# A change to a kernel

A Trainium2 kernel in raw Bass. Each change is traced through the code before it is run; then its result is given, and at the end why.

## The inputs

From the reference program:

~~~python
D_MODEL = 1024
BATCH = 1
SEQ = 128
DEPTH = 1
DEC_BATCH = 1
DEC_SEQ = 512
PAST_LEN = 256
GRID_W = 64
D_MIX = D_MODEL
D_RWKV = D_MIX // 2
D_CONV = D_MIX - D_RWKV
HEAD_DIM = 64
N_RWKV_HEADS = D_RWKV // HEAD_DIM
CONV_WIDTH = 31
LORA_W = 64
LORA_A = 64
LORA_G = 128
N_GROUPS = 4
N_EXP_PER_GROUP = 8
N_EXPERTS = N_GROUPS * N_EXP_PER_GROUP
TOP_K = 2
D_EXPERT = 256
N_MOD = 6
RMS_EPS = 1e-6
LN_EPS = 1e-5
GN_EPS = 64e-5
SHIFT_COLS = 3 * D_RWKV + LORA_W + LORA_A
IN_COLS = SHIFT_COLS + LORA_G + 2 * D_CONV
kernel_name = 'hymba_rwkv7_conformer_hmoe_diffusion_step'
~~~

The reference program's inputs, by name, type and shape:

~~~text
x_prompt: float32 [1, 128, 1024]
x_sample: float32 [1, 512, 1024]
state_rwkv: float32 [1, 1, 2, 8, 64, 64]
c: float32 [1, 1024]
c_ctx: float32 [1024]
ada_w: float32 [1, 1024, 6144]
ada_b: float32 [1, 6144]
norm1_g: float32 [1, 1024]
w_in: float32 [1, 1024, 2816]
tshift_mu: float32 [1, 2, 1664]
decay_w0: float32 [1, 2, 512]
decay_lora_b: float32 [1, 2, 64, 512]
iclr_a0: float32 [1, 2, 512]
iclr_lora_b: float32 [1, 2, 64, 512]
key_k: float32 [1, 2, 512]
key_a: float32 [1, 2, 512]
bonus_r_k: float32 [1, 2, 8, 64]
gate_lora_b: float32 [1, 128, 512]
gn_g: float32 [1, 512]
gn_b: float32 [1, 512]
conv_dw_w: float32 [1, 31, 512]
conv_dw_b: float32 [1, 512]
conv_ln_g: float32 [1, 512]
conv_ln_b: float32 [1, 512]
w_out: float32 [1, 1024, 1024]
norm2_g: float32 [1, 1024]
router_group_w: float32 [1, 1024, 4]
router_group_b: float32 [1, 4]
router_expert_w: float32 [1, 1024, 32]
router_expert_b: float32 [1, 32]
expert_w_gate: float32 [1, 32, 1024, 256]
expert_w_up: float32 [1, 32, 1024, 256]
expert_w_down: float32 [1, 32, 256, 1024]
final_norm_g: float32 [1024]
~~~

## The kernel

This version passes the check below. Parts that the changes do not touch are left out, as marked.

~~~python
from contextlib import ExitStack
import concourse.bass as bass
from concourse import mybir
F32 = mybir.dt.float32
I32 = mybir.dt.int32
U32 = mybir.dt.uint32
ALU = mybir.AluOpType
ACT = mybir.ActivationFunctionType
AX_X = mybir.AxisListType.X
P = 128
D = 1024
KD = D // P
TP, TS = 128, 512
T = TP + TS
TILES = T // P
DR = 512
PAIRS = DR // P
C = 64
LORA_COL = 3 * DR
IN_COLS = 2816
CONV_COL = LORA_COL + 256
CW = 31
NEXP, NGRP, EPG, DE = 32, 4, 8, 256
RMS_EPS, LN_EPS, GN_EPS = 1e-6, 1e-5, 64e-5
KAPPA = 0.6065306597126334
ZT = T + 3
ZP, ZS = 1, TP + 2
UT = T + 45
UP, US = 15, TP + 30
CT = T + 15
PAR_ROWS = [("mu", 26), ("w0", 8), ("a0", 8), ("kk", 8), ("ka", 8), ("rk", 8), ("gng", 4), ("gnb", 4),
            ("cb", 4), ("clg", 4), ("clb", 4), ("n1g", 8), ("ab", 16)]
PAR = {}
# ... lines 34 to 37 left out
NPAR = _at
CONSTS = [("ident", 128), ("headones", 128), ("ones", 128), ("gmask", 128), ("scanmask", 512),
          ("before", 128), ("expiota", 32), ("lanes", 8), ("ovi", 24), ("sel", 2)]
COFF = {}
# ... lines 42 to 45 left out
NCONST = _at
class Chain:
    def __init__(self, eng, sem):
        self.eng, self.sem, self.n = eng, sem, 0
    def __call__(self, ins):
        self.n += 1
        ins.then_inc(self.sem, 1)
        self.eng.wait_ge(self.sem, self.n)
    def announce(self, ins, sem, n):
        ins.then_inc(sem, 1)
        self.eng.wait_ge(sem, n)
def build(nc, ins, consts, pos, outs):
    ctx = ExitStack()
    with ctx:
        def sem(name):
            return ctx.enter_context(nc.semaphore(name))
        def dram(name, shape, dt=F32):
            return nc.dram_tensor(name, shape, dt, kind="Internal").ap()
        ARENA = 53200
        arena = ctx.enter_context(nc.sbuf_tensor("arena", [P, ARENA], F32))
        psum = [ctx.enter_context(nc.psum_tensor(f"bank{i}", [P, 512], F32)) for i in range(8)]
        def view(off, *shape):
            n = 1
            for s in shape:
                n *= s
            v = arena[:, off:off + n]
            if len(shape) == 2:
                v = v.rearrange("p (a b) -> p a b", b=shape[1])
            if len(shape) == 3:
                v = v.rearrange("p (a b c) -> p a b c", b=shape[1], c=shape[2])
            return v
        class Region:
            def __init__(self, start, end=ARENA):
                self.at, self.end = start, end
            def take(self, *shape):
                n = 1
                for s in shape:
                    n *= s
                off = self.at
                self.at += n
                assert self.at <= self.end, (self.at, self.end)
                return view(off, *shape)
# ... lines 88 to 95 left out
        def const(name):
            return cst[:, COFF[name]:COFF[name] + dict(CONSTS)[name]]
        ident, headones, ones = const("ident"), const("headones"), const("ones")
# ... lines 99 to 106 left out
        GC = 16
        COLS = GC * C
# ... lines 109 to 111 left out
        VP = regr.take(C + COLS)
        unit_at = regr.at
        BK = regr.take(GC, 2 * C)
        EI = SG
        KN = CS
        inva, invb = regr.take(COLS), regr.take(COLS)
        UL = inva.rearrange("p (s t) -> p s t", t=32)
        WI, WTMP = (x.rearrange("p (s j) -> p s j", j=16) for x in (invb[:, 0:512], invb[:, 512:1024]))
        WB = invb.rearrange("p (n q j) -> p n q j", q=2, j=16)
        TA = Y1 = inva.rearrange("p (n t) -> p n t", t=32)
        def unit_set():
            return regr.take(GC, 2 * C), regr.take(GC, P), regr.take(GC, P), regr.take(2 * GC, 2 * C)
        set0 = unit_set()
        unit_end = regr.at
        PC = [regr.take(GC) for _ in range(2)]
        chain_at = regr.at
        ST = regr.take(2, 8, C)
        XS = regr.take(2 * 8 * C)
        SL = XS.rearrange("p (a b) -> p a b", b=P)
        SP_ = regr.take(8, C)
# ... lines 132 to 137 left out
        AR, BKT, SAV, GM = ([set0[k], set1[k]] for k in range(4))
        S0 = zlora[:, 0:8 * C].rearrange("p (a b) -> p a b", b=C)
        NADA, NWIN = 3, 5
# ... lines 141 to 162 left out
        EGU_FROM = [16 * len(range(b, 22, NWIN)) for b in range(NWIN)]
# ... lines 164 to 182 left out
        def tok_src(i):
            return ins["x_prompt"][0] if i == 0 else ins["x_sample"][0, (i - 1) * P:i * P, :]
        ZTILES = [("lora", 12)]
# ... lines 186 to 188 left out
        NZ = len(ZTILES)
        ZDONE = {tile: n + 1 for n, (_, tile) in enumerate(ZTILES)}
        HALF = T // 2
        def ada_load(m):
            sp = nc.sync
            if m >= NADA:
                sp.wait_ge(s_adamm, m - NADA + 1)
            sp.dma_start(adaw[:, m % NADA], ins["ada_w"][m]).then_inc(s_adaw[m % NADA], 16)
            if m >= 4:
                if m == 4:
                    sp.wait_ge(s_xT, TILES)
                if m >= 6:
                    sp.wait_ge(s_modblk, m - 5)
                sp.dma_start(adab[0:2, m % 2],
                             ins["ada_b"][0:1, m * 512:(m + 1) * 512].broadcast_to([2, 512])).then_inc(s_adab[m % 2], 16)
        def win_tile(n):
            nc.sync.dma_start(wring[:, n % NWIN].rearrange("p k c -> p (k c)"), ins["w_in"][ZTILES[n][1]]
                              ).then_inc(s_win[n % NWIN], 16)
# ... lines 207 to 230 left out
        def ada_taken(chain, m):
            act = nc.scalar
            act.wait_ge(s_adamm, m + 1)
            if m >= 2:
                act.wait_ge(s_modT, m - 1)
            chain.announce(nc.scalar.activation(adatmp[:, m % 2], psum[m % 2][:, :], ACT.Copy), s_adatmp, m + 1)
        def conv_pieces(lo, hi):
            return [(UP, lo[:, 0:TP]), (US, lo[:, TP:HALF]), (US + HALF - TP, hi[:, 0:HALF])]
# ... lines 239 to 264 left out
        def act_front():
# ... lines 266 to 287 left out
            act.wait_ge(s_rows, ROWS_ALL)
            nc.scalar.activation(crow[0:16, :], crow[0:16, :], ACT.Silu).then_inc(s_silu, 1)
            def square_sum(i):
                act.wait_ge(s_xt[i], 32 if i else 16)
                if i:
                    act.wait_ge(s_posadd, i)
                chain.announce(nc.scalar.activation(sqr, xt[:, i], ACT.Square, accum_out=small[:, i:i + 1]),
                               s_xstat, i + 1)
                act.wait_ge(s_var, i + 1)
                nc.scalar.activation(small[:, 8 + i:9 + i], small[:, i:i + 1], ACT.Sqrt).then_inc(s_std, 1)
# ... lines 298 to 318 left out
        ROWS_ALL = 16 * 16
        def mod_block(chain, m):
            dve, i = nc.vector, m - 4
            dve.wait_ge(s_modT, m + 1)
            dve.wait_ge(s_adab[m % 2], 16 * (i // 2 + 1))
            if i >= 2:
                dve.wait_ge(s_modst[m % 2], 16 * (i // 2))
            chain.announce(nc.vector.tensor_tensor(modblk[0:2, m % 2], psum[2][0:2, :], adab[0:2, m % 2], ALU.add),
                           s_modblk, i + 1)
# ... lines 328 to 363 left out
            def normed(i):
                x = xt[:, i]
                if i:
                    dve.wait_ge(s_xt[i], 32)
                    chain.announce(nc.vector.tensor_tensor(x, x, post[i - 1], ALU.add), s_posadd, i)
                dve.wait_ge(s_xstat, i + 1)
                chain.announce(nc.vector.tensor_scalar(small[:, i:i + 1], small[:, i:i + 1], 1.0 / D, RMS_EPS,
                                                       ALU.mult, ALU.add), s_var, i + 1)
                dve.wait_ge(s_std, i + 1)
                chain(nc.vector.reciprocal(small[:, 16 + i:17 + i], small[:, 8 + i:9 + i]))
                chain.announce(nc.vector.tensor_scalar(x, x, small[:, 16 + i:17 + i], None, ALU.mult), s_xn, i + 1)
# ... lines 375 to 403 left out
        def pool_front():
            for i in range(8):
                nc.gpsimd.wait_ge(s_modblk, i + 1)
                nc.gpsimd.dma_start(modrows[:, (4 + i) * 512:(5 + i) * 512], modblk[0:2, i % 2]
                                    ).then_inc(s_modst[i % 2], 16)
        def ada_block(m):
            pe = nc.tensor
            pe.wait_ge(s_adaw[m % NADA], 16 * (m // NADA + 1))
            if m >= 2:
                pe.wait_ge(s_adatmp, m - 1)
            w = adaw[:, m % NADA].rearrange("p (k n) -> p k n", k=KD)
            for k in range(KD):
                g = 32 * (k % 4)
                mm = nc.tensor.matmul(psum[m % 2][g:g + 32, :], condP[:, k, :], w[:, k, :], start=(k < 4), stop=(k >= 4))
            mm.then_inc(s_adamm, 1)
# ... lines 419 to 445 left out
        def pe_front():
# ... lines 447 to 451 left out
            nc.tensor.transpose(psum[3][:, NPAR:at], convrow[0:CW * 4, :], ident[0:CW * 4, 0:CW * 4])
            nc.tensor.transpose(psum[3][:, at:at + 16], crow[0:16, :], ident[0:16, 0:16]).then_inc(s_rowsT, 1)
            for i in range(TILES):
                pe.wait_ge(s_xn, i + 1)
# ... lines 456 to 474 left out
        UNITS = [[(d, j, ZS, TS, (j - j0) * TS) for j in (j0, j0 + 1)] for d in range(2) for j0 in (0, 2)]
        UNITS.append([(d, j, ZP, TP, (4 * d + j) * TP) for d in range(2) for j in range(4)])
        NU = len(UNITS)
        def steps(u):
            return 2 if u == NU - 1 else 8
        def step_at(u, i):
            return 8 * u + i
        def chunks(u, i):
            return list(range(i, GC, steps(u)))
        def pcol(name, d, j):
            c = PAR[name] + 4 * d + j
            return par[:, c:c + 1]
        def current(z, seg):
            d, _, off, n, _ = seg
            return z[:, off:off + n][:, ::-1] if d else z[:, off:off + n]
        def previous(z, seg):
            d, _, off, n, _ = seg
            return z[:, off + 1:off + 1 + n][:, ::-1] if d else z[:, off - 1:off - 1 + n]
        def halves(u):
            return [[s for s in UNITS[u] if s[4] // 512 == h] for h in range(2)]
        EARLY = ["shift_r", "shift_k", "shift_v", "lora_w", "lora_a", "square", "scan", "norm", "exp", "kn", "kp"]
        FILL = ["ar", "bk", "gram0", "gram1", "gram2", "gram3", "invload", "bonus", "scale", "turn_bk", "turn_v", "mv"]
        INVERT = ["inv0", "inv1", "inv2", "inv3", "inv4", "invstore", "place", "merge_y", "merge_z"]
        CHAIN = ["X", "T", "S", "Y"]
        ENGINES = ("pe", "act", "dve", "sp", "pool")
        Z_PLACES = [-3.2 + 0.1 * n for n in range(16)] + [-1.40, -1.2, -1.0, -0.73, -0.68, -0.62]
        ADA_PLACES = [-3.2 + 0.1 * n + 0.03 for n in range(8)]
        PLACES = {
# ... lines 503 to 539 left out
        def tap_place(j, k):
            return -2.93 + 0.25 * j + 0.008 * k
# ... lines 542 to 564 left out
        USES = {"lora_w": [("lw0", 0), ("lw1", 1)], "lora_a": [("la0", 2), ("la1", 3)],
# ... lines 566 to 572 left out
        BANK = {use: bank for uses in USES.values() for use, bank in uses}
        FILLED, READ = {}, {}
# ... lines 575 to 578 left out
        def read_count(u, use):
            return READ[u, use]
        s_read = [sem(f"prep_bank_read{b}") for b in range(4)]
        def wait_read(eng, u, use):
            eng.wait_ge(s_read[BANK[use]], read_count(u, use))
        def wait_free(pe, u, use):
            if read_count(u, use) > 1:
                pe.wait_ge(s_read[BANK[use]], read_count(u, use) - 1)
        s_summed = sem("prep_bank_filled")
        def wait_filled(eng, u, use):
            eng.wait_ge(s_summed, FILLED[u, use])
# ... lines 590 to 656 left out
        def act_mix(chain):
            act = nc.scalar
            for ev, u, i in order("act"):
# ... lines 660 to 680 left out
                if ev in ("shift_r", "shift_k", "shift_v"):
# ... lines 682 to 686 left out
                    X = (XR, XK, VP[:, C:])[m]
# ... lines 688 to 777 left out
        def dve_mix(chain):
            dve = nc.vector
            def gc(x):
                return x.rearrange("p (g c) -> p g c", c=C)
            chain(nc.vector.memset(VP[:, 0:C], 0.0))
            chain.announce(nc.vector.memset(E1[:, :, 0:1], 1.0), s_pads, 1)
            for ev, u, i in order("dve"):
# ... lines 785 to 821 left out
                elif ev in ("shift_r", "shift_k", "shift_v"):
                    m = ("shift_r", "shift_k", "shift_v").index(ev)
                    X = (XR, XK, VP[:, C:])[m]
# ... lines 825 to 1001 left out
        def pool_mix(chain):
            pool = nc.gpsimd
            for ev, u, i in order("pool"):
                if ev == "scale":
                    b = u % 2
                    wait_filled(pool, u, "g7")
                    pool.wait_ge(s_bk, u + 1)
                    chain.announce(nc.gpsimd.tensor_tensor(BK, BK, PC[b].unsqueeze(2).broadcast_to([P, GC, 2 * C]),
                                                           ALU.mult), s_bkh, u + 1)
# ... lines 1011 to 1162 left out
        EXPERT = 3 * 2048
        NB = 5
        ebuf = [ARENA - (n + 1) * EXPERT for n in range(NB)]
        regp = Region(wbase, ebuf[NB - 1])
        x2 = regp.take(TILES, D)
        CAP = P // 2
        NHOT = 6
        NPAIR = (NEXP - NHOT) // 2
        NTILE = NHOT + 1 + NPAIR
        SECOND = NHOT + NPAIR
        ROWS = [(0, (0,)), (1, (0,))]
        for m in range(NPAIR):
            ROWS.append((NHOT + 1 + m, (NHOT + m, SECOND + m)))
            if m % 2 and m // 2 < NHOT - 1:
                ROWS.append((m // 2 + 2, (m // 2 + 1,)))
        LOADS = []
        for _tile, _ranks in ROWS:
            LOADS += [k for k in _ranks if k not in LOADS]
        LAST_USE = {k: n for n, (_tile, _ranks) in enumerate(ROWS) for k in _ranks}
        NOV = 20
        NSLOT = NTILE + NOV
        tab = regp.take(NSLOT, 4)
        ovid = regp.take(24)
        eid = regp.take(32)
# ... lines 1187 to 1196 left out
        h2d = dram("tokens_for_experts", [T, D])
# ... lines 1198 to 1210 left out
        HC = [(0, 328), (328, CT)]
        def conv_tokens(i):
            at = 0 if i == 0 else P + 15 + (i - 1) * P
            return slice(at, at + P)
        def sp_out():
# ... lines 1216 to 1224 left out
            sp.dma_start(rw_e, ins["router_expert_w"][0].rearrange("(k p) n -> p k n", p=P)).then_inc(s_rw, 16)
            sp.dma_start(rb[:, 0:4], ins["router_group_b"].broadcast_to([P, 4])).then_inc(s_rw, 16)
            sp.dma_start(rb[:, 4:36], ins["router_expert_b"].broadcast_to([P, 32])).then_inc(s_rw, 16)
            for i in range(TILES):
                sp.dma_start(x2[:, i], tok_src(i)).then_inc(s_x2in, 16)
            for c in range(2):
                for dst, m in ((g1b, 2), (sh2b, 3), (gain2, 4)):
                    sp.dma_start(dst[:, c], modrows[c:c + 1, m * D:(m + 1) * D].broadcast_to([P, D])
                                 ).then_inc(s_modb, 16)
            sp.dma_start(h2, ins["norm2_g"].broadcast_to([P, D])).then_inc(s_modb, 16)
        def experts_load(i):
            sp = nc.sync
# ... lines 1237 to 1322 left out
        def dve_out(chain):
            dve = nc.vector
            def centre(j):
                y = ysum[:, j]
                dve.wait_ge(s_gmean, j + 1)
                for h in range(2):
                    c = slice(h * HALF, (h + 1) * HALF)
                    ins_ = nc.vector.scalar_tensor_tensor(y[:, c], psum[h][:, 0:HALF], -1.0 / 64, y[:, c],
                                                          ALU.mult, ALU.add)
                    if h == 0:
                        chain(ins_)
                chain.announce(ins_, s_gd, j + 1)
# ... lines 1335 to 1375 left out
            dve.wait_ge(s_x2in, 16 * TILES)
            def taken(i):
                dve.wait_ge(s_h2t, i + 1)
                chain.announce(nc.vector.tensor_copy(h2T[:, 4:8], psum[5][:, :].rearrange("p (k t) -> p k t", t=P)),
                             s_h2Td, i + 1)
# ... lines 1381 to 1402 left out
        def act_out(chain):
            act = nc.scalar
            def square(j):
                act.wait_ge(s_gd, j + 1)
                if j >= 2:
                    act.wait_ge(s_gvar, j - 1)
                chain.announce(nc.scalar.activation(sq2[:, j % 2, 0:T], ysum[:, j], ACT.Square), s_gsq, j + 1)
# ... lines 1410 to 1431 left out
            for i in range(TILES):
# ... lines 1433 to 1441 left out
                act.wait_ge(s_h2, i + 1)
                act.dma_start(h2d[i * P:(i + 1) * P, :], h2).then_inc(s_h2st, 16)
                act.wait_ge(s_h2t, i + 1)
                chain.announce(nc.scalar.activation(h2T[:, 0:4], psum[4][:, :].rearrange("p (k t) -> p k t", t=P),
                                                  ACT.Copy), s_h2Ta, i + 1)
        NLANE = 2 * TILES
# ... lines 1448 to 1451 left out
        both, base = routing.take(TILES, 32), routing.take(TILES + 1, 32)
        pick = routing.take(2, TILES, 32)
# ... lines 1454 to 1457 left out
        r_, ob, kk_, big, tl = (routing.take(2, TILES) for _ in range(5))
        aa, cap0, dd, isov, row0 = (routing.take(2, TILES) for _ in range(5))
        nt, inc, ovb = routing.take(32), routing.take(32), routing.take(32)
        key, rank, at_, ce, t32 = (routing.take(32) for _ in range(5))
# ... lines 1462 to 1468 left out
        MISS = 1 << 20
        NG = 4
        regm = Region(zbase, wbase)
        xe, xeT = regm.take(NG, D), regm.take(2, KD, P)
        hid, hidT = regm.take(2, 256), regm.take(2, 2, P)
        eo = regm.take(3, D)
        rtab = regm.take(4)
        OVB = NEXP % NB
        OVSTEP = 8
        rege = Region(zbase, wbase)
        NF = 3
        ya, yb = rege.take(NF, D), rege.take(NF, D)
        g2b, fgain, fsq = rege.take(2, D), rege.take(D), rege.take(D)
        s_edw = [sem(f"expert_down_landed{b}") for b in range(NB)]
        s_rtab = sem("round_table_landed")
        s_ids = sem("experts_by_rank_ready")
        OV_LOADS = len(range(OVB, NEXP, NB))
        OV_GATHERS = len(range(0, NTILE, NG))
        OV_SCATTERS = len(range(0, NTILE - 2, 2))
        s_mx, s_ge, s_oh, s_rank, s_ent = (sem(n) for n in (
            "gate_logits_centred", "gate_exponentials", "experts_picked", "ranks_summed", "slot_entries_ready"))
        s_tinit0, s_tinit, s_scat, s_tab, s_ovst = (sem(n) for n in (
            "slot_blank_ready", "slots_blank", "slots_filled", "slots_read", "overflow_list_ready"))
        s_gat = [sem(f"expert_rows_gathered{b}") for b in range(NG)]
        s_escat = [sem(f"expert_out_scattered{b}") for b in range(2)]
        s_fst = [sem(f"final_stored{b}") for b in range(NF)]
        s_et, s_eTa, s_eTd = (sem(n) for n in (
            "expert_rows_turned", "xeT_low_ready", "xeT_high_ready"))
        s_gu, s_silu2, s_hid, s_ht, s_hT, s_edown, s_eoa, s_eod = (sem(n) for n in (
            "gate_up_summed", "gate_silu_done", "hidden_ready", "hidden_turned", "hiddenT_ready", "down_summed",
            "expert_out_low", "expert_out_high"))
# ... lines 1500 to 1504 left out
        def dve_route(chain):
# ... lines 1506 to 1516 left out
            def first_max(vals, n, out, top, low):
                sh = [P, TILES, n]
                im = iotam[:, 0:n].unsqueeze(1).broadcast_to(sh)
                cand = seq_[:, :, 0:n]
                chain(nc.vector.tensor_reduce(top, vals, AX_X, ALU.max))
                chain(nc.vector.tensor_tensor(cand, vals, top.unsqueeze(2).broadcast_to(sh), ALU.is_ge))
                chain(nc.vector.tensor_tensor(cand, cand, im, ALU.mult))
                chain(nc.vector.tensor_reduce(low, cand, AX_X, ALU.min))
                chain(nc.vector.tensor_tensor(out, im, low.unsqueeze(2).broadcast_to(sh), ALU.is_equal))
# ... lines 1526 to 1553 left out
            w3 = [P, 32, 32]
            chain(nc.vector.scalar_tensor_tensor(key, n_e, 32.0, iotam, ALU.mult, ALU.subtract))
            chain(nc.vector.tensor_tensor(cmp_, key.unsqueeze(1).broadcast_to(w3), key.unsqueeze(2).broadcast_to(w3),
                                          ALU.is_gt))
            chain(nc.vector.tensor_reduce(rank, cmp_, AX_X, ALU.add))
            chain(nc.vector.tensor_scalar(t32, rank, float(SECOND), float(CAP * NSLOT - NPAIR), ALU.is_ge, ALU.mult))
            chain(nc.vector.scalar_tensor_tensor(at_, rank, 1.0, rank, ALU.is_ge, ALU.add))
            chain(nc.vector.tensor_tensor(at_, at_, t32, ALU.add))
            chain(nc.vector.tensor_scalar(ce, rank, float(NHOT), float(P - CAP), ALU.is_lt, ALU.mult))
            chain(nc.vector.tensor_scalar(t32, rank, 1.0, float(P), ALU.is_lt, ALU.mult))
            chain(nc.vector.scalar_tensor_tensor(ce, ce, float(CAP), t32, ALU.add, ALU.add))
            chain(nc.vector.tensor_tensor(t32, n_e, ce, ALU.subtract))
            chain(nc.vector.tensor_scalar(nt, t32, 0.0, None, ALU.is_gt))
            for c in range(1, 5):
                chain(nc.vector.scalar_tensor_tensor(nt, t32, float(P * c), nt, ALU.is_gt, ALU.add))
            chain(nc.vector.tensor_tensor_scan(inc, const("ones")[:, 0:32], nt, 0.0, ALU.mult, ALU.add))
            chain(nc.vector.tensor_tensor(ovb, inc, nt, ALU.subtract))
            four = [P, 2, TILES, 32]
            chain(nc.vector.tensor_tensor(pick, oh, both.unsqueeze(1).broadcast_to(four), ALU.mult))
            chain(nc.vector.tensor_reduce(r_, pick, AX_X, ALU.add))
            for per_expert, per_row in ((at_, aa), (ovb, ob)):
                chain(nc.vector.tensor_tensor(pick, oh, per_expert.unsqueeze(1).unsqueeze(1).broadcast_to(four), ALU.mult))
                chain(nc.vector.tensor_reduce(per_row, pick, AX_X, ALU.add))
            chain(nc.vector.tensor_scalar(big, aa, float(NHOT + 1), float(P - CAP), ALU.is_lt, ALU.mult))
            chain(nc.vector.tensor_scalar(cap0, aa, 1.0, float(P), ALU.is_lt, ALU.mult))
            chain(nc.vector.scalar_tensor_tensor(big, big, float(CAP), cap0, ALU.add, ALU.add))
            chain(nc.vector.tensor_tensor(dd, r_, big, ALU.subtract))
            chain(nc.vector.tensor_scalar(isov, dd, 0.0, None, ALU.is_ge))
            chain(nc.vector.tensor_scalar(kk_, dd, float(P), None, ALU.is_ge))
            for c in range(2, 5):
                chain(nc.vector.scalar_tensor_tensor(kk_, dd, float(P * c), kk_, ALU.is_ge, ALU.add))
            chain(nc.vector.scalar_tensor_tensor(cap0, r_, float(P), cap0, ALU.is_ge, ALU.mult))
            chain(nc.vector.scalar_tensor_tensor(row0, r_, float(NSLOT), aa, ALU.mult, ALU.add))
            chain(nc.vector.scalar_tensor_tensor(row0, cap0, (1.0 - P * NSLOT) / P, row0, ALU.mult, ALU.add))
            chain(nc.vector.scalar_tensor_tensor(tl, dd, float(NSLOT), ob, ALU.mult, ALU.add))
            chain(nc.vector.scalar_tensor_tensor(tl, kk_, 1.0 - P * NSLOT, tl, ALU.mult, ALU.add))
            chain(nc.vector.scalar_tensor_tensor(tl, tl, float(NTILE), row0, ALU.add, ALU.subtract))
            chain(nc.vector.tensor_tensor(tl, tl, isov, ALU.mult))
            chain(nc.vector.tensor_tensor(tl, tl, row0, ALU.add))
            chain(nc.vector.tensor_copy(sloti.bitcast(I32), tl.rearrange("p a b -> p (a b)")))
            tok = const("lanes")[:, 0:TILES]
# ... lines 1595 to 1616 left out
        def act_route(chain):
            act = nc.scalar
            act.wait_ge(s_mx, 1)
            chain.announce(nc.scalar.activation(gexp, gexp, ACT.Exp), s_ge, 1)
            act.wait_ge(s_mx, 2)
            chain.announce(nc.scalar.activation(t3, t3, ACT.Exp), s_ge, 2)
        def pe_route():
            pe = nc.tensor
            pe.wait_ge(s_oh, 1)
            flat = both.rearrange("p i e -> p (i e)")
            nc.tensor.matmul(psum[2][:, 0:160], const("before"), flat, start=True, stop=True)
            nc.tensor.matmul(psum[3][:, 0:160], ones, flat, start=True, stop=True).then_inc(s_rank, 1)
        def pool_route(chain):
            pool = nc.gpsimd
            pool.wait_ge(s_tinit0, 1)
            pool.dma_start(slots.rearrange("(p a) b -> p a b", p=P), initt.bitcast(I32)).then_inc(s_tinit, 16)
            pool.wait_ge(s_wo, TILES)
            pool.wait_ge(s_lg, TILES)
            chain(nc.gpsimd.memset(xe, 0.0))
            pool.wait_ge(s_tinit, 16)
            pool.wait_ge(s_ent, 1)
            for n in range(NLANE):
                pool.indirect_dma_start(out=slots, out_offset=At(ap=sloti[:, n:n + 1].bitcast(U32), axis=0),
                                        in_=ent[:, n, :].bitcast(I32), in_offset=None).then_inc(s_scat, 16)
        def act_table():
            act = nc.scalar
            act.wait_ge(s_scat, 16 * NLANE)
            act.dma_start(tab.bitcast(I32), slots.rearrange("(p a) b -> p a b", p=P)).then_inc(s_tab, 16)
        def gather(pool, n):
            if n >= NG:
                pool.wait_ge(s_et, n - NG + 1)
            pool.indirect_dma_start(out=xe[:, n % NG], out_offset=None, in_=h2d,
                                    in_offset=At(ap=tab[:, ROWS[n][0], 0:1].bitcast(U32), axis=0),
                                    bounds_check=T - 1, oob_is_err=False).then_inc(s_gat[n % NG], 16)
        def scatter(pool, n):
            pool.wait_ge(s_eoa, n + 1)
            pool.wait_ge(s_eod, n + 1)
            pool.indirect_dma_start(out=yexp, out_offset=At(ap=tab[:, ROWS[n][0], 1:2].bitcast(U32), axis=0),
                                    in_=eo[:, n % 2], in_offset=None,
                                    bounds_check=2 * T - 1, oob_is_err=False).then_inc(s_escat[n % 2], 16)
        def pool_experts(chain):
            pool = nc.gpsimd
            pool.wait_ge(s_tab, 16)
            pool.wait_ge(s_h2st, 16 * TILES)
            for n in range(NG - 1):
                gather(pool, n)
            for n in range(NTILE - 2):
                if n + NG - 1 < NTILE:
                    gather(pool, n + NG - 1)
                scatter(pool, n)
        def overflow_rounds(engine):
            engine.wait_ge(s_ovst, 1)
            return engine.value_load(ovid[0:1, 23:24].bitcast(I32), min_val=1, max_val=NOV)
        def slot_column(n):
            return slots.rearrange("(p a) b -> p a b", p=P)[:, bass.ds(n, 1), :]
        def sp_overflow():
# ... lines 1673 to 1676 left out
            with sp.Fori(0, rounds) as i:
                sp.wait_ge(s_edown, i * OVSTEP + free)
                e = sp.value_load(ovid[0:1, bass.ds(i, 1)].bitcast(I32), min_val=0, max_val=NEXP - 1)
                for j, name in enumerate(("expert_w_gate", "expert_w_up", "expert_w_down")):
                    sp.dma_start(view(ebuf[OVB] + 2048 * j, 2048), ins[name][0, bass.ds(e, 1)].rearrange(
                        "o (p c) f -> p (o c f)", p=P)).then_inc(s_edw[OVB] if j == 2 else s_egu[OVB], 16)
            sp.wait_ge(s_escat[0], rounds * 16 + 16 * (OV_SCATTERS + 1))
            sp.wait_ge(s_escat[1], 8 * NTILE)
        def pool_overflow():
            pool = nc.gpsimd
            rounds = overflow_rounds(pool)
            last_token, last_row = pool.to_reg(T - 1), pool.to_reg(2 * T - 1)
            with pool.Fori(0, rounds) as i:
                pool.wait_ge(s_escat[0], i * 16 + 16 * OV_SCATTERS)
                pool.dma_start(rtab.unsqueeze(1).bitcast(I32), slot_column(i + NTILE)).then_inc(s_rtab, 16)
                pool.wait_ge(s_rtab, i * 16 + 16)
                pool.wait_ge(s_et, i * OVSTEP + (NTILE - NG + 1))
                pool.sem_inc(s_ovgo, 1)
                pool.indirect_dma_start(out=xe[:, 0], out_offset=None, in_=h2d,
                                        in_offset=At(ap=rtab[:, 0:1].bitcast(U32), axis=0),
                                        bounds_check=last_token, oob_is_err=False).then_inc(s_gat[0], 16)
                pool.wait_ge(s_eoa, i + (NTILE + 1))
                pool.wait_ge(s_eod, i + (NTILE + 1))
                pool.sem_inc(s_ovgo, 1)
                pool.indirect_dma_start(out=yexp, out_offset=At(ap=rtab[:, 1:2].bitcast(U32), axis=0),
                                        in_=eo[:, 2], in_offset=None,
                                        bounds_check=last_row, oob_is_err=False).then_inc(s_escat[0], 16)
            scatter(pool, NTILE - 2)
            scatter(pool, NTILE - 1)
        def pe_overflow():
            pe = nc.tensor
            with pe.Fori(0, overflow_rounds(pe)) as i:
                pe.wait_ge(s_gat[0], i * 16 + 16 * (OV_GATHERS + 1))
                pe.wait_ge(s_eTa, i + NTILE)
                pe.wait_ge(s_eTd, i + NTILE)
                for c in range(KD):
                    mm = nc.tensor.transpose(psum[c // 4][:, (c % 4) * P:(c % 4 + 1) * P], xe[:, 0, c::KD], ident)
                mm.then_inc(s_et, OVSTEP)
                pe.wait_ge(s_eTa, i + (NTILE + 1))
                pe.wait_ge(s_eTd, i + (NTILE + 1))
                pe.wait_ge(s_egu[OVB], i * 32 + (EGU_FROM[OVB] + 32 * OV_LOADS + 32))
                pe.wait_ge(s_hid, i + NTILE)
                gu, wd = wview(ebuf[OVB])
                for c in range(KD):
                    mm = nc.tensor.matmul(psum[2][:, :], xeT[:, 0, c], gu[:, :, c, :], start=(c == 0), stop=(c == KD - 1))
                mm.then_inc(s_gu, 1)
                pe.wait_ge(s_hid, i + (NTILE + 1))
                pe.wait_ge(s_hT, i + NTILE)
                for c in range(2):
                    mm = nc.tensor.transpose(psum[4][:, c * P:(c + 1) * P], hid[:, 0, c::2], ident)
                mm.then_inc(s_ht, 1)
                pe.wait_ge(s_hT, i + (NTILE + 1))
                pe.wait_ge(s_eoa, i + NTILE)
                pe.wait_ge(s_eod, i + NTILE)
                pe.wait_ge(s_edw[OVB], i * 16 + (16 * OV_LOADS + 16))
                for h in range(2):
                    for c in range(2):
                        mm = nc.tensor.matmul(psum[5 + h][:, :], hidT[:, 0, c], wd[:, c, h * 512:(h + 1) * 512],
                                              start=(c == 0), stop=(c == 1))
                mm.then_inc(s_edown, OVSTEP)
        def act_overflow():
            act = nc.scalar
            with act.Fori(0, overflow_rounds(act)) as i:
                act.wait_ge(s_et, i * OVSTEP + (NTILE + OVSTEP))
                act.wait_ge(s_gu, i + NTILE)
                nc.scalar.activation(xeT[:, 0, 0:4], psum[0][:, :].rearrange("p (k t) -> p k t", t=P),
                                     ACT.Copy).then_inc(s_eTa, 1)
                act.wait_ge(s_gu, i + (NTILE + 1))
                nc.scalar.activation(hid[:, 0], psum[2][:, 0:256], ACT.Silu).then_inc(s_silu2, 1)
                act.wait_ge(s_edown, i * OVSTEP + (NTILE + OVSTEP))
                act.wait_ge(s_rtab, i * 16 + 16)
                act.wait_ge(s_escat[0], i * 16 + 16 * OV_SCATTERS)
                nc.scalar.activation(eo[:, 2, 0:512], psum[5][:, :], ACT.Copy, scale=rtab[:, 2:3]).then_inc(s_eoa, 1)
        def dve_overflow():
            dve = nc.vector
            with dve.Fori(0, overflow_rounds(dve)) as i:
                dve.wait_ge(s_et, i * OVSTEP + (NTILE + OVSTEP))
                dve.wait_ge(s_gu, i + NTILE)
                nc.vector.tensor_copy(xeT[:, 0, 4:8], psum[1][:, :].rearrange("p (k t) -> p k t", t=P)).then_inc(s_eTd, 1)
                dve.wait_ge(s_silu2, i + (NTILE + 1))
                nc.vector.tensor_tensor(hid[:, 0], hid[:, 0], psum[2][:, 256:512], ALU.mult).then_inc(s_hid, 1)
                dve.wait_ge(s_ht, i + (NTILE + 1))
                nc.vector.tensor_copy(hidT[:, 0], psum[4][:, 0:256].rearrange("p (k t) -> p k t", t=P)).then_inc(s_hT, 1)
                dve.wait_ge(s_edown, i * OVSTEP + (NTILE + OVSTEP))
                dve.wait_ge(s_rtab, i * 16 + 16)
                dve.wait_ge(s_escat[0], i * 16 + 16 * OV_SCATTERS)
                nc.vector.tensor_scalar(eo[:, 2, 512:1024], psum[6][:, :], rtab[:, 2:3], None, ALU.mult).then_inc(s_eod, 1)
        def wview(b):
            gu = view(b, 4096).rearrange("p (m c f) -> p m c f", m=2, c=KD)
            return gu, view(b + 4096, 2, D)
        def column_tiles(n):
            ranks = ROWS[n][1]
            w = P // len(ranks)
            return [(slice(w * j, w * j + w), ebuf[LOADS.index(k) % NB]) for j, k in enumerate(ranks)]
        def pe_experts():
            pe = nc.tensor
            def turn(n):
                pe.wait_ge(s_gat[n % NG], 16 * (n // NG + 1))
                if n:
                    pe.wait_ge(s_eTa, n)
                    pe.wait_ge(s_eTd, n)
                for c in range(KD):
                    mm = nc.tensor.transpose(psum[c // 4][:, (c % 4) * P:(c % 4 + 1) * P], xe[:, n % NG, c::KD], ident)
                mm.then_inc(s_et, 1)
            def gate_up(n):
                pe.wait_ge(s_eTa, n + 1)
                pe.wait_ge(s_eTd, n + 1)
                for k in ROWS[n][1]:
                    i = LOADS.index(k)
                    pe.wait_ge(s_egu[i % NB], EGU_FROM[i % NB] + 32 * (i // NB + 1))
                if n >= 2:
                    pe.wait_ge(s_hid, n - 1)
                for c in range(KD):
                    for r, b in column_tiles(n):
# ... lines 1791 to 1794 left out
            def down(n):
                pe.wait_ge(s_hid, n + 1)
                if n:
                    pe.wait_ge(s_hT, n)
                for c in range(2):
                    mm = nc.tensor.transpose(psum[4][:, c * P:(c + 1) * P], hid[:, n % 2, c::2], ident)
                mm.then_inc(s_ht, 1)
                pe.wait_ge(s_hT, n + 1)
                if n:
                    pe.wait_ge(s_eoa, n)
                    pe.wait_ge(s_eod, n)
                for k in ROWS[n][1]:
                    i = LOADS.index(k)
                    pe.wait_ge(s_edw[i % NB], 16 * (i // NB + 1))
                for h in range(2):
                    for c in range(2):
# ... lines 1811 to 1822 left out
        def act_experts(chain):
            act = nc.scalar
            def turned(n):
                act.wait_ge(s_et, n + 1)
                if n >= 2:
                    act.wait_ge(s_gu, n - 1)
                chain.announce(nc.scalar.activation(xeT[:, n % 2, 0:4], psum[0][:, :].rearrange("p (k t) -> p k t", t=P),
                                                  ACT.Copy), s_eTa, n + 1)
            def out(n):
                act.wait_ge(s_edown, n + 1)
                if n >= 2:
                    act.wait_ge(s_escat[n % 2], 16 * (n // 2))
                chain.announce(nc.scalar.activation(eo[:, n % 2, 0:512], psum[5][:, :], ACT.Copy,
                                                  scale=tab[:, ROWS[n][0], 2:3]), s_eoa, n + 1)
# ... lines 1837 to 1844 left out
        def dve_experts(chain):
            dve = nc.vector
            def turned(n):
                dve.wait_ge(s_et, n + 1)
                if n >= 2:
                    dve.wait_ge(s_gu, n - 1)
                chain.announce(nc.vector.tensor_copy(xeT[:, n % 2, 4:8], psum[1][:, :].rearrange("p (k t) -> p k t", t=P)),
                             s_eTd, n + 1)
            def out(n):
                dve.wait_ge(s_edown, n + 1)
                if n >= 2:
                    dve.wait_ge(s_escat[n % 2], 16 * (n // 2))
                chain.announce(nc.vector.tensor_scalar(eo[:, n % 2, 512:1024], psum[6][:, :], tab[:, ROWS[n][0], 2:3], None,
                                                     ALU.mult), s_eod, n + 1)
            dve.wait_ge(s_tab, 16)
            turned(0)
            for n in range(NTILE):
                dve.wait_ge(s_silu2, n + 1)
                chain.announce(nc.vector.tensor_tensor(hid[:, n % 2], hid[:, n % 2], psum[2 + n % 2][:, 256:512],
                                                     ALU.mult), s_hid, n + 1)
# ... lines 1865 to 1870 left out
        def tok_dst(i):
            return outs["y_prompt"][0] if i == 0 else outs["y_sample"][0, (i - 1) * P:i * P, :]
        def sp_end():
            sp = nc.sync
            for c in range(2):
                sp.dma_start(g2b[:, c], modrows[c:c + 1, 5 * D:6 * D].broadcast_to([P, D])).then_inc(s_fg, 16)
            sp.dma_start(fgain, ins["final_norm_g"].rearrange("(o n) -> o n", o=1).broadcast_to([P, D])
                         ).then_inc(s_fg, 16)
            for i in range(TILES):
                if i >= NF:
                    sp.wait_ge(s_fst[i % NF], 16 * (i // NF))
                for k, dst in enumerate((ya, yb)):
                    sp.dma_start(dst[:, i % NF], yexp[k * T + i * P:k * T + (i + 1) * P, :]).then_inc(s_fin_in[i % NF], 16)
# ... lines 1884 to 1886 left out
            def residual(i):
                y = ya[:, i % NF]
                dve.wait_ge(s_ysum, i + 1)
                chain(nc.vector.tensor_tensor(y, y, g2b[:, int(i > 0)], ALU.mult))
                chain.announce(nc.vector.tensor_tensor(x2[:, i], x2[:, i], y, ALU.add), s_xf, i + 1)
# ... lines 1892 to 1903 left out
        def act_end(chain):
            act = nc.scalar
            for i in range(TILES):
                act.wait_ge(s_xf, i + 1)
                chain.announce(nc.scalar.activation(fsq, x2[:, i], ACT.Square, accum_out=small[:, i:i + 1]),
                             s_xstat, 2 * TILES + i + 1)
                act.wait_ge(s_var, 2 * TILES + i + 1)
                chain.announce(nc.scalar.activation(small[:, 8 + i:9 + i], small[:, i:i + 1], ACT.Sqrt), s_std, 2 * TILES + i + 1)
                act.wait_ge(s_fout, i + 1)
                act.dma_start(tok_dst(i), ya[:, i % NF]).then_inc(s_fst[i % NF], 16)
            for b, stored in enumerate(s_fst):
                act.wait_ge(stored, 16 * len(range(b, TILES, NF)))
        def pool_end(chain):
            pool = nc.gpsimd
            for i in range(TILES):
                pool.wait_ge(s_fin_in[i % NF], 32 * (i // NF + 1))
                chain.announce(nc.gpsimd.tensor_tensor(ya[:, i % NF], ya[:, i % NF], yb[:, i % NF], ALU.add),
                               s_ysum, i + 1)
# ... lines 1922 to 1937 left out
        def _(act):
            chain = act_front()
            act_mix(chain)
            act_out(chain)
            act_route(chain)
            act_table()
            act_experts(chain)
            act_overflow()
            act_end(chain)
        @block.vector
        def _(dve):
            chain = dve_front()
            dve_mix(chain)
            dve_out(chain)
            dve_route(chain)
            dve_experts(chain)
            dve_overflow()
            dve_end(chain)
        @block.gpsimd
        def _(pool):
            chain = Chain(nc.gpsimd, g_self)
            pool_front()
            pool_mix(chain)
            pool_route(chain)
            pool_experts(chain)
            pool_overflow()
            pool_end(chain)
        @block.tensor
        def _(pe):
            pe_front()
            pe_mix()
            pe_out()
            pe_route()
            pe_experts()
            pe_overflow()
def _constants():
# ... lines 1974 to 1981 left out
    c["scanmask"] = np.tile((np.arange(512) % C != 0) * 1.0, (P, 1))
    c["before"] = (i[:, None] < i[None]) * 1.0
    c["expiota"] = np.tile(np.arange(NEXP) - 64, (P, 1))
    c["lanes"] = np.tile(i[:, None], (1, 8)) + 128.0 * np.arange(8)[None]
    c["ovi"] = np.tile(np.arange(24), (P, 1))
    c["sel"] = (i[:, None] % 32 == np.arange(2)[None]) * 1.0
    return np.concatenate([c[n] for n, _ in CONSTS], 1).astype(np.float32)
def _positions():
    import numpy as np
    t = np.arange(TS)
    q = D // 4
    f = (1.0 / (np.float32(10000.0) ** (np.arange(q, dtype=np.float32) / np.float32(q)))).astype(np.float32)
    a = (t // 64).astype(np.float32)[:, None] * f
    b = (t % 64).astype(np.float32)[:, None] * f
    return np.concatenate([np.sin(a), np.cos(a), np.sin(b), np.cos(b)], 1).astype(np.float32)
def _by_tile(w, n):
    import numpy as np
    k, c = w.shape
    return np.ascontiguousarray(w.reshape(k // P, P, c // n, n).transpose(2, 1, 0, 3)).reshape(c // n, P, k // P * n)
_INS = ("x_prompt", "x_sample", "state_rwkv", "c", "c_ctx", "ada_w", "ada_b", "norm1_g", "w_in", "tshift_mu",
# ... lines 2002 to 2005 left out
_OUTS = (("y_prompt", (1, TP, D)), ("y_sample", (1, TS, D)), ("new_state", (1, 1, 2, 8, C, C)))
def kernel(**inputs):
# ... lines 2008 to 2016 left out
    aps = {name: nc.dram_tensor(name, a.shape, mybir.dt.from_np(a.dtype), kind="ExternalInput").ap()
           for name, a in arrays.items()}
    outs = {name: nc.dram_tensor(f"out_{name}", shape, F32, kind="ExternalOutput").ap() for name, shape in _OUTS}
# ... lines 2020 to 2023 left out
~~~

## The check

Each version is built for the chip and then run in the instruction-level simulator with its race detector on. The run must end, and the outputs must be finite and agree with the reference within bounds. A version can fail by a data race, a semaphore race, a deadlock, NaN or inf, wrong values, a read of memory that it has not written, or a refusal by the build. The simulator fills memory that was never written with NaN and refuses most reads of bytes that still belong to an earlier tile. The race detector takes semaphore waits and drains, with what follows from them, as order. Queue order serves between TensorE's matmuls and transposes, except in the row-tile case below; on another engine it does not order a compute instruction's write after an earlier compute instruction's read, whatever the distance. It also counts as data races, when nothing orders them, two engines on one PSUM bank and 32-partition quadrant, reads included; two matmuls from different row tiles of one tiling mode into one bank and quadrant; and two Pool instructions in which different Q7 cores both read or both write the same 16 partitions, the cores being counted from each operand's start partition. A wait on an engine's compute instruction covers its earlier compute instructions. Most reads of SBUF or PSUM bytes last written under another tensor's name are refused, padding included.

## Change 1, to the kernel above

~~~diff
--- before.py
+++ after.py
@@ -1167,14 +1167,16 @@
         x2 = regp.take(TILES, D)
         CAP = P // 2
         NHOT = 6
-        NPAIR = (NEXP - NHOT) // 2
-        NTILE = NHOT + 1 + NPAIR
-        SECOND = NHOT + NPAIR
+        NPAIR, NQUAD = 7, 3
+        NTILE = NHOT + 1 + NPAIR + NQUAD
+        SECOND, COLD = NHOT + NPAIR, NHOT + 2 * NPAIR
         ROWS = [(0, (0,)), (1, (0,))]
-        for m in range(NPAIR):
-            ROWS.append((NHOT + 1 + m, (NHOT + m, SECOND + m)))
-            if m % 2 and m // 2 < NHOT - 1:
-                ROWS.append((m // 2 + 2, (m // 2 + 1,)))
+        taken = {"S": 0, "P": 0, "Q": 0}
+        for kind in "PPSPQSSPSPSPPQQ":
+            m = taken[kind]
+            taken[kind] += 1
+            ROWS.append({"S": (2 + m, (1 + m,)), "P": (NHOT + 1 + m, (NHOT + m, SECOND + m)),
+                         "Q": (NHOT + 1 + NPAIR + m, tuple(COLD + m + NQUAD * j for j in range(4)))}[kind])
         LOADS = []
         for _tile, _ranks in ROWS:
             LOADS += [k for k in _ranks if k not in LOADS]
@@ -1557,11 +1559,18 @@
                                           ALU.is_gt))
             chain(nc.vector.tensor_reduce(rank, cmp_, AX_X, ALU.add))
             chain(nc.vector.tensor_scalar(t32, rank, float(SECOND), float(CAP * NSLOT - NPAIR), ALU.is_ge, ALU.mult))
+            for k, step in [(COLD, -CAP * NSLOT)] + [(COLD + NQUAD * j, CAP // 2 * NSLOT - NQUAD) for j in (1, 2, 3)]:
+                chain(nc.vector.tensor_scalar(at_, rank, float(k), float(step), ALU.is_ge, ALU.mult))
+                chain(nc.vector.tensor_tensor(t32, t32, at_, ALU.add))
             chain(nc.vector.scalar_tensor_tensor(at_, rank, 1.0, rank, ALU.is_ge, ALU.add))
             chain(nc.vector.tensor_tensor(at_, at_, t32, ALU.add))
             chain(nc.vector.tensor_scalar(ce, rank, float(NHOT), float(P - CAP), ALU.is_lt, ALU.mult))
             chain(nc.vector.tensor_scalar(t32, rank, 1.0, float(P), ALU.is_lt, ALU.mult))
             chain(nc.vector.scalar_tensor_tensor(ce, ce, float(CAP), t32, ALU.add, ALU.add))
+            chain(nc.vector.tensor_scalar(t32, rank, float(COLD), float(-CAP // 2), ALU.is_ge, ALU.mult))
+            chain(nc.vector.tensor_tensor(ce, ce, t32, ALU.add))
+            chain(nc.vector.scalar_tensor_tensor(at_, ce, float(NSLOT), at_, ALU.mult, ALU.add))
+            chain(nc.vector.tensor_tensor(both, both, ce.unsqueeze(1).broadcast_to(B5), ALU.subtract))
             chain(nc.vector.tensor_tensor(t32, n_e, ce, ALU.subtract))
             chain(nc.vector.tensor_scalar(nt, t32, 0.0, None, ALU.is_gt))
             for c in range(1, 5):
@@ -1570,20 +1579,17 @@
             chain(nc.vector.tensor_tensor(ovb, inc, nt, ALU.subtract))
             four = [P, 2, TILES, 32]
             chain(nc.vector.tensor_tensor(pick, oh, both.unsqueeze(1).broadcast_to(four), ALU.mult))
-            chain(nc.vector.tensor_reduce(r_, pick, AX_X, ALU.add))
+            chain(nc.vector.tensor_reduce(dd, pick, AX_X, ALU.add))
             for per_expert, per_row in ((at_, aa), (ovb, ob)):
                 chain(nc.vector.tensor_tensor(pick, oh, per_expert.unsqueeze(1).unsqueeze(1).broadcast_to(four), ALU.mult))
                 chain(nc.vector.tensor_reduce(per_row, pick, AX_X, ALU.add))
-            chain(nc.vector.tensor_scalar(big, aa, float(NHOT + 1), float(P - CAP), ALU.is_lt, ALU.mult))
-            chain(nc.vector.tensor_scalar(cap0, aa, 1.0, float(P), ALU.is_lt, ALU.mult))
-            chain(nc.vector.scalar_tensor_tensor(big, big, float(CAP), cap0, ALU.add, ALU.add))
-            chain(nc.vector.tensor_tensor(dd, r_, big, ALU.subtract))
+            chain(nc.vector.tensor_scalar(cap0, aa, float(2 * P * NSLOT), float(P), ALU.is_ge, ALU.mult))
             chain(nc.vector.tensor_scalar(isov, dd, 0.0, None, ALU.is_ge))
             chain(nc.vector.tensor_scalar(kk_, dd, float(P), None, ALU.is_ge))
             for c in range(2, 5):
                 chain(nc.vector.scalar_tensor_tensor(kk_, dd, float(P * c), kk_, ALU.is_ge, ALU.add))
-            chain(nc.vector.scalar_tensor_tensor(cap0, r_, float(P), cap0, ALU.is_ge, ALU.mult))
-            chain(nc.vector.scalar_tensor_tensor(row0, r_, float(NSLOT), aa, ALU.mult, ALU.add))
+            chain(nc.vector.scalar_tensor_tensor(cap0, dd, float(-P), cap0, ALU.is_ge, ALU.mult))
+            chain(nc.vector.scalar_tensor_tensor(row0, dd, float(NSLOT), aa, ALU.mult, ALU.add))
             chain(nc.vector.scalar_tensor_tensor(row0, cap0, (1.0 - P * NSLOT) / P, row0, ALU.mult, ALU.add))
             chain(nc.vector.scalar_tensor_tensor(tl, dd, float(NSLOT), ob, ALU.mult, ALU.add))
             chain(nc.vector.scalar_tensor_tensor(tl, kk_, 1.0 - P * NSLOT, tl, ALU.mult, ALU.add))
~~~

### Trace

1. Hunks in the diff's order.
- Layout: `NPAIR, NQUAD = 7, 3`. `NTILE` goes from 20 to 17, `NSLOT = NTILE + NOV` from 40 to 37. `SECOND` becomes 13 and `COLD` 20. `ROWS` comes from a string, and quad tiles use four ranks each.
- Rank arithmetic: `at_` serves as scratch for quad steps added to `t32`. `ce` drops by 32 for cold ranks, `at_` gains `ce * NSLOT`, and `both` loses `ce`.
- Row arithmetic: `dd` is now reduced straight from `pick`, the `big` lines go, `cap0` comes from `aa`, and `row0` from `dd`.
- Indirectly touched: every count derived from `NTILE`, among them `OV_GATHERS`, `OV_SCATTERS`, and the waits on `s_escat`, `s_et` and `s_gat`.

2. Is `ROWS` complete? "PPSPQSSPSPSPPQQ" has 7 P, 5 S and 3 Q, which with the two leading rows makes 17 = `NTILE`. S gives tiles 2..6 with ranks 1..5. P gives tiles 7..13 with ranks 6..12 and 13..19. Q gives tiles 14..16; for m=0 the ranks are (20,23,26,29), for m=2 (22,25,28,31). All 32 ranks and tiles 0..16 appear once, rank 0 being used for two tiles. The dict `taken` is separate from the local `def taken` inside `dve_out`.

3. Can four experts share the five weight buffers? `LOADS` appends a quad's ranks consecutively, so their indices mod 5 differ. The fourth reuses a buffer whose load lies two places before the quad, hence an earlier row. The load wait itself is in left-out lines of `experts_load`, but the printed `LAST_USE` is still computed from the new `ROWS`.

4. Are quad matmuls legal? `column_tiles` gives `w = 32` and output slices 0, 32, 64, 96. The Trainium skill's PSUM page says `first_mm` clears bits per bank and 32-partition quadrant, so four interleaved groups in distinct quadrants do not clear one another. They are column tiles, not row tiles, and may share a bank. The matmul lines are left out, but they already consume this slice form.

5. Slot numbers, with N = 37. Rank 6: `at_` = 7. Rank 13: 14 + 64N - 7 = 7 + 64N. Rank 20: 21 + (64N - 7) - 64N = 14. Rank 23: 14 + 32N - 3 + 3 = 14 + 32N. Rank 31: 32 - 7 + 3(32N - 3) = 16 + 96N. These match `ROWS`.

6. Capacities. Rank 0: 64 + 64 + 128 = 256. Ranks 1..5: 128. Ranks 6..19: 64. Ranks from 20: `float(-CAP // 2)` is -32, giving 32. Adding `ce * N` to `at_` and taking `ce` from `both` cancels in `row0 = dd*N + aa`. For rank 0 `aa` is 256N = 9472, the threshold `2 * P * NSLOT`. The greatest other value is 16 + 128N = 4752, so `cap0` selects rank 0 only. `dd >= -128` is then r >= 128, as before. These integers are far below 2^24.

7. Is the scratch ordered? Each new DVE line goes through `chain`, which increments and waits. `at_` is written before each read, and its final form is rebuilt from `rank`. `B5` is defined in left-out lines. The matmuls that read `both` start on `s_oh`; the rank sums that follow wait on their result in left-out lines of `dve_route`. `r_` is merely unused now.

8. Space: `tab` shrinks from 160 to 148 columns, and no new buffer is taken.

9. Derived counts. `OV_GATHERS = len(range(0, 17, 4))` = 5, the gathers of rows 0, 4, 8, 12, 16. `OV_SCATTERS = len(range(0, 15, 2))` = 8. `pool_experts` scatters rows 0..14, so `s_escat[0]` reaches 128 = 16*8 and `s_escat[1]` gets rows 1, 3, ..., 13: 7*16 = 112.

10. Overflow and tail. Each round adds 16 to `s_escat[0]`. Then `scatter(pool, 15)` increments `s_escat[15 % 2]`, bringing `s_escat[1]` to 128. `scatter(pool, 16)` increments `s_escat[0]`, bringing it to 16*rounds + 144. The SP wait `rounds * 16 + 16 * (OV_SCATTERS + 1)` asks for exactly that and closes.

11. What of the other wait, `sp.wait_ge(s_escat[1], 8 * NTILE)`? It asks for 8*17 = 136. Before the change there were ten odd rows in 0..19, giving 160 = 8*20. With 17 rows the odd ones are 1, 3, 5, 7, 9, 11, 13, 15: eight scatters, 128. Overflow scatters go only to `s_escat[0]`, and no printed line increments `s_escat[1]` otherwise. The expression was right only for an even tile count, and the diff leaves it alone. SP therefore stops at 128 of 136.

12. What follows from that? `sp_end` comes after it and loads `ya`, `yb` with `s_fin_in`. `pool_end` waits `s_fin_in[i % NF] >= 32`, DVE waits `s_ysum`, and ACT waits `s_xf`. All stall, and the run does not end.

13. Another count with the same origin: `pool.wait_ge(s_et, i * OVSTEP + (NTILE - NG + 1))`. Formerly it asked for 17, past the turn of row 16, the last user of `xe[:, 0]`. Now it asks for 14, while row 16 is still gathered into `xe[:, 16 % 4]` = `xe[:, 0]`. Is the overflow gather ordered after `turn(16)`? Before it the Pool has passed only `scatter(14)`, with `s_eoa`, `s_eod` >= 15, and the completion of that scatter. Whether `turn(16)` precedes `down(14)` in the PE queue is in left-out lines of `pe_experts`. If it does not, `xe[:, 0]` is overwritten early, and both gathers feed `s_gat[0]` while `turn(16)` waits for 80. That stays an open possible race.

14. Other overflow reuse: `xeT[:, 0]` waits for `s_gu >= 17`, all rows' gate-ups. `psum[2]` waits for `s_hid >= 17`, which covers row 16. The silu write of `hid[:, 0]` waits for `s_gu >= 18`, incremented by PE after its row 16 transposes. These close.

15. Weighing: the routing arithmetic and the tile list hold. The wait for 136 on a semaphore that ends at 128 fails on every schedule. The gather hazard of step 13 would be met earlier but depends on an unseen PE order. The forecast is a hang of SP at the end of `sp_overflow`, with a data or semaphore race on `xe[:, 0]` and `s_gat[0]` as the lesser chance.

Verdict before the run: it deadlocks (chance of passing: 3 in 100).

### Result

The version failed with a data race.

~~~text
RaceCondition: Single-core race (core 0)
WRITE(arena) without proper synchronization with prior op READ(arena) which is PE instruction #3076, but this WRITE is only synchronized with PE instructions through #3043. The current op is SDMA packets on SWDGE queue 0 (qPoolDynamic) engines 0,1,2,3,4,5,6,7,8,9,10,11,12,13,14,15 (#52 on engine 0).
Prior Instruction I-9668 :  PE Matmult wait:S[xeT_high_ready]>=16 out=[dt.float32@bank0_set:[[512, 128], [1, 128]]] in=[dt.float32@arena_set:[[53200, 128], [1, 128]], dt.float32@arena_set+2574:[[53200, 128], [8, 128]]] start_tensor_calc=True stop_tensor_calc=True is_transpose=True tile_size=(128, 128) tile_position=(0, 0) 
Current Instruction I-5657 :  PL DMACopy out=[dt.float32@arena_set+2574:[[53200, 128], [1, 1024]]] in=[dt.float32@tokens_for_experts_set:[[1024, 640], [1, 1024]], dt.uint32@arena_set+12814:[[53200, 128], [1, 1]], R[Pool_val_639_5627]] queue=qPoolDynamic mode=Copy oob_is_err=False cce_op=AluOpType.bypass single_packet=False ant_dge_precooked=False  update:S[expert_rows_gathered0]+=16
~~~

## Trying a fix

Step 13 left this open: it is `turn(16)` reading `xe[:, 0]` (PE #3076, `xeT_high_ready` >= 16) while the overflow gather, covered only through #3043, rewrites it. A repair that keeps the overflow gather in `xe[:, 0]` must wait for all 17 turns, and any repair must correct step 11's `8 * NTILE` to odd rows.

~~~diff
--- before.py
+++ after.py
@@ -1688,5 +1688,5 @@
                         "o (p c) f -> p (o c f)", p=P)).then_inc(s_edw[OVB] if j == 2 else s_egu[OVB], 16)
             sp.wait_ge(s_escat[0], rounds * 16 + 16 * (OV_SCATTERS + 1))
-            sp.wait_ge(s_escat[1], 8 * NTILE)
+            sp.wait_ge(s_escat[1], 16 * (NTILE // 2))
         def pool_overflow():
             pool = nc.gpsimd
@@ -1697,5 +1697,5 @@
                 pool.dma_start(rtab.unsqueeze(1).bitcast(I32), slot_column(i + NTILE)).then_inc(s_rtab, 16)
                 pool.wait_ge(s_rtab, i * 16 + 16)
-                pool.wait_ge(s_et, i * OVSTEP + (NTILE - NG + 1))
+                pool.wait_ge(s_et, i * OVSTEP + NTILE)
                 pool.sem_inc(s_ovgo, 1)
                 pool.indirect_dma_start(out=xe[:, 0], out_offset=None, in_=h2d,
~~~

Waiting for 17 orders the first overflow gather after `turn(16)`, so neither `xe[:, 0]` nor `s_gat[0]` is touched early; later rounds wait for 17 + 8i, exactly the previous round's total. Every gather is issued before the loop, so `turn(16)` needs nothing further from Pool. SP now asks for 128, which eight odd scatters supply. The remaining risk is a wrong value or wait in left-out lines, such as `free`, which the race hid; passing is likely. Chance of passing: 84 in 100.

The patched version passed the check.

The run confirms that the two waits together pass; neither hunk was tested alone, so the mend of `8 * NTILE` rests on the count, and the patched version was not run on a chip. It cures the fault: 17 reaches the last user of `xe[:, 0]` and no later turn. The overlap that it takes away with `turn(16)` was the race; the first overflow gather already followed `turn(14)`, because `scatter(14)` waits for `s_eoa` >= 15. No further place to mend shows in the printed code.

## Why change 1 failed

The deciding rule comes from the check: a DMA's write needs semaphore order after the PE's read. Before the change the same wait asked for 17 of 20 turns, which reached row 16, slot 0's last user, because 20 % 4 is 0; 17 % 4 is 1. A chip is exposed too: the Trainium skill's overview makes engines independent and unsynchronised access a real hazard, so row 16 could be transposed from overflow tokens (not run).

The trace in hindsight. Step 13 had the right pair and numbers, 14 against 17, but left it "an open possible race" because the PE order was unseen. Step 15 noted that this hazard would be met earlier, yet called the race the lesser chance, although no printed wait covered `turn(16)`. The race detector needs a missing order, not a bad interleaving.

The printed code pointed further. `dve_experts` calls only `turned(0)` before its loop, which suggests one turn ahead per trip, so nothing indicated that `turn(16)` precedes `down(14)`. The old guard's exact 17 for slot 0 marked the wait as the intended protection.

Step 13's remark that the row 16 and overflow gathers both feed `s_gat[0]` while `turn(16)` waits for 80 is sound. In the patched version the wait for 17 also orders the overflow increment after that wait.

The second fault, 136 asked of a semaphore that ends at 128, recounts correctly, and the patched version asks for 128. The hang itself was not run.

To carry over. When a tile count changes, recompute for each ring slot reused after the loop which tile used it last, and whether the waits before the reuse reach that tile. For a fixed slot 0, a wait of `NTILE - NG + 1` reaches the last user by itself only while `NTILE` is a multiple of `NG`; otherwise another wait has to order the reuse.
